# A change to a kernel

A Trainium2 kernel in raw Bass for eight cores. Each change is traced through the code before it is run; then its result is given, and at the end why.

## The inputs

From the reference program:

~~~python
D_MODEL = 1024
BATCH = 8
SEQ = 8192
DEPTH = 1
DEC_BATCH = 16
DEC_SEQ = 32
CHUNK = 64
D_MIX = D_MODEL
D_POOL = D_MIX // 2
D_HG = D_MIX - D_POOL
POOL_WINDOWS = (2, 4, 8, 16)
N_POOL_GROUPS = len(POOL_WINDOWS)
POOL_GROUP = D_POOL // N_POOL_GROUPS
POOL_HIST = max(POOL_WINDOWS) - 1
HG_HEAD_DIM = 128
HG_HEADS = D_HG // HG_HEAD_DIM
D_IN = D_POOL + 4 * D_HG
D_FF = -(-8 * D_MODEL // (3 * 256)) * 256
EPS = 1e-6
def setup_inputs(seed: int = 0) -> dict:
    key = jax.random.key(seed)
    ks = jax.random.split(key, 20)
    f32 = jnp.float32
    def nrm(k, shape, scale):
        return jax.random.normal(k, shape, f32) * scale
    return {
        "x_prompt": nrm(ks[0], (BATCH, SEQ, D_MODEL), 1.0),
        "x_sample": nrm(ks[1], (DEC_BATCH, DEC_SEQ, D_MODEL), 1.0),
        "cache_pool": nrm(ks[2], (DEPTH, DEC_BATCH, POOL_HIST, D_POOL), 1.0),
        "state_hgrn": nrm(ks[3], (DEPTH, DEC_BATCH, HG_HEADS, HG_HEAD_DIM, HG_HEAD_DIM), 0.5),
        "g_pre_mix": 1.0 + nrm(ks[4], (DEPTH, D_MODEL), 0.05),
        "w_in": nrm(ks[5], (DEPTH, D_MODEL, D_IN), D_MODEL ** -0.5),
        "w_pool": nrm(ks[6], (DEPTH, N_POOL_GROUPS, POOL_GROUP, POOL_GROUP), POOL_GROUP ** -0.5),
        "pool_scale": 1.0 + nrm(ks[7], (DEPTH, D_POOL), 0.05),
        "lb_logits": nrm(ks[8], (DEPTH + 1, D_HG), 0.5),
        "g_hg_norm": 1.0 + nrm(ks[9], (DEPTH, HG_HEAD_DIM), 0.05),
        "w_out": nrm(ks[10], (DEPTH, D_MIX, D_MODEL), D_MIX ** -0.5),
        "g_post_mix": 1.0 + nrm(ks[11], (DEPTH, D_MODEL), 0.05),
        "g_pre_ffn": 1.0 + nrm(ks[12], (DEPTH, D_MODEL), 0.05),
        "w_gate": nrm(ks[13], (DEPTH, D_MODEL, D_FF), D_MODEL ** -0.5),
        "w_up": nrm(ks[14], (DEPTH, D_MODEL, D_FF), D_MODEL ** -0.5),
        "w_down": nrm(ks[15], (DEPTH, D_FF, D_MODEL), D_FF ** -0.5),
        "g_post_ffn": 1.0 + nrm(ks[16], (DEPTH, D_MODEL), 0.05),
    }
~~~

## The kernel

This version passes the check below. Parts that the changes do not touch are left out, as marked.

~~~python
from contextlib import ExitStack
import numpy as np
import concourse.bass as bass
import concourse.mybir as mybir
from concourse.bass_utils import run_bass_kernel_spmd
F32 = mybir.dt.float32
BF16 = mybir.dt.bfloat16
AF = mybir.ActivationFunctionType
ALU = mybir.AluOpType
D = 1024
DIN = 2560
DFF = 2816
NFC = DFF // 128
SEQ = 8192
TT = 512
NT_FULL = SEQ // TT
CH = 32
EPS = 1e-6
NSLOT = 4
# ... lines 20 to 22 left out
RD = float(D) ** 0.5
RH = float(128) ** 0.5
# ... lines 25 to 29 left out
    maskneg = np.where((s // CH == t // CH) & (s <= t), -1.0, 0.0).astype(np.float32)
    band = np.zeros((128, 4, 128), np.float32)
    band0 = np.zeros((128, 4, 128), np.float32)
    bandp = np.zeros((128, 4, 16), np.float32)
# ... lines 34 to 39 left out
    bands_s = np.zeros((64, 2, 4, 64), np.float32)
# ... lines 41 to 50 left out
def ns(t):
    return 1 if t == 0 else 4
def pt(t):
    return 64 if t == 0 else 128
def tk(t):
# ... lines 56 to 61 stand in the diff
def w_units(t, b):
    if b in ("q", "f"):
        return [("W", t, b, i) for i in range(4)]
# ... lines 65 to 78 stand in the diff
    cast = [("N1C", t, j) for j in range(ns(t))]
    tr = [("N1T", t, j) for j in range(ns(t))]
# ... lines 81 to 85 left out
    return out
# ... lines 87 to 93 stand in the diff
        side.setdefault(int(first + k * step), []).extend(it)
def merge(main, side):
    out = []
    for k, it in enumerate(main):
        out.append(it)
        out += side.get(k, [])
    for k in sorted(side):
        if k >= len(main):
# ... lines 102 to 174 stand in the diff
    for fc in range(NFC):
# ... lines 176 to 179 left out
    side = {}
    t1, t2 = p + 1, p + 2
# ... lines 182 to 194 left out
    if t2 <= NT:
        side.setdefault(2, []).append(("XL", t2))
# ... lines 197 to 205 stand in the diff
    t1, t2 = p + 1, p + 2
    main = []
    side = {}
# ... lines 209 to 216 stand in the diff
            side.setdefault(2 * j + 5, []).append(("N2S", t1, j))
            side.setdefault(2 * j + 7, []).append(("N2C", t1, j))
# ... lines 219 to 221 left out
    for k, (nh, b) in enumerate(((0, 0), (0, 1), (0, 2), (1, 0), (1, 1), (1, 2))):
# ... lines 223 to 230 left out
        for j in range(4):
# ... lines 232 to 236 left out
            if b == 2 and nh == 1:
# ... lines 238 to 244 stand in the diff
    return merge(main, side)
# ... lines 246 to 250 left out
    if it[0] in ("G", "U"):
# ... lines 252 to 255 left out
def place_blocks(items):
    num, keys, begin, end = {}, [], [], []
    for i, it in enumerate(items):
# ... lines 259 to 267 left out
    ins = {}
    for n, (key, rep) in enumerate(keys):
        free = end[n - NSLOT] + 1 if n >= NSLOT else 0
        assert free <= begin[n], (n, key, free, begin[n])
        if 2 <= n < NSLOT:
# ... lines 273 to 280 stand in the diff
    out = []
    for i, it in enumerate(items):
# ... lines 283 to 297 left out
    def wait_ge(self, sem, val):
        if val > self.top.get(sem.name, 0):
            self.top[sem.name] = val
            self.h.wait_ge(sem, val)
def build_program(NT=NT_FULL):
# ... lines 303 to 310 left out
    def sb(name, shape, dt):
        return stack.enter_context(nc.sbuf_tensor(name, list(shape), dt))
# ... lines 313 to 318 left out
    gpre_d = din("g_pre_mix", [D])
    win_d = din("w_in", [D, DIN])
    wpool_d = din("w_pool", [4, 128, 128])
    pscale_d = din("pool_scale", [512])
    lbl_d = din("lb_logits", [2, 512])
    ghg_d = din("g_hg_norm", [128])
    wout_d = din("w_out", [D, D])
    gpm_d = din("g_post_mix", [D])
    gffn_d = din("g_pre_ffn", [D])
# ... lines 328 to 331 left out
    cid_d = din("c_ident", [128, 128])
    cmk_d = din("c_maskneg", [128, 128])
    cbd_d = din("c_band", [128, 512])
    cb0_d = din("c_band0", [128, 512])
    cbp_d = din("c_bandp", [128, 64])
    cbs_d = din("c_bands_s", [64, 512])
# ... lines 338 to 347 left out
    xb = [sb(f"xb{i}", [128, 4, D], F32) for i in range(3)]
# ... lines 349 to 355 left out
    sgg_p = sb("sgg", [128, 4, 512], BF16)
    ufp = sb("ufp", [128, 512], F32)
# ... lines 358 to 364 stand in the diff
    dec_p = sb("dec", [128, 4, 16], F32)
    dec_s = sb("dec_s", [128, 4, 2], F32)
    attm = sb("attm", [128, 4, 128], BF16)
    yhg = sb("yhg", [128, 512], BF16)
    yT_p = sb("yT", [128, 8, TT], BF16)
    hT_p = sb("hT", [128, NFC, TT], BF16)
# ... lines 371 to 380 stand in the diff
    band = sb("band", [128, 4, 128], BF16)
    bandp = sb("bandp", [128, 4, 16], BF16)
# ... lines 383 to 386 left out
    gpre, gffn, pscale = cst[:, 0:8], cst[:, 8:16], cst[:, 16:20]
    lbt = cst[:, 20:28].rearrange("p (a h) -> p a h", a=2)
    lbv, lc0, lc1, ghg, mhalf = cst[:, 28:32], cst[:, 32:36], cst[:, 36:40], cst[:, 40:41], cst[:, 41:45]
    def late(chunk, n):
        return hT_p[:, chunk:chunk + n, :].rearrange("p a n -> p (a n)")
    tmpw = hT_p[:, 0:4, :]
    wpT = late(4, 1).rearrange("p (g d) -> p g d", g=4)
    wpool = late(5, 1).rearrange("p (g d) -> p g d", g=4)
    actT_s = late(6, 1).rearrange("p (k n) -> p k n", k=8)
    u_s, hist, v_s, sgg_s = hT_p[0:64, 7, :], hT_p[0:64, 8, :], hT_p[0:64, 9, :], hT_p[0:64, 10, :]
    qf_s = late(11, 1)[:, 0:256].rearrange("p (h n) -> p h n", h=4)
    nkT_s = late(11, 1)[:, 256:512].rearrange("p (h n) -> p h n", h=4)
    band0 = late(12, 1).rearrange("p (g d) -> p g d", g=4)
    bands_s = late(13, 1)[0:64, :].rearrange("p (a g n) -> p a g n", a=2, g=4)
# ... lines 401 to 406 stand in the diff
    for it in items:
        k = it[0] + it[2] if it[0] == "W" else it[0]
        count[k] = count.get(k, 0) + 1
# ... lines 410 to 416 stand in the diff
        bank_prev[key] = on_bank.get(b)
        on_bank[b] = key
    for it in items:
# ... lines 420 to 423 left out
        elif k in ("G", "U"):
# ... lines 425 to 442 stand in the diff
            put(0, it)
# ... lines 444 to 450 left out
    for it in items:
        if it[0] in ("N1C", "N2C"):
# ... lines 453 to 456 left out
        if it[0] in ("N1S", "N2S", "FQ", "OS", "DQ"):
            jk_prev[it] = on_jk
            on_jk = it
    gate_no = {}
    for it in items:
# ... lines 462 to 467 stand in the diff
            ends[num[block_of(it)]] = it
# ... lines 469 to 471 left out
    for it in items:
# ... lines 473 to 481 left out
    names = ["const_dve", "const_act", "const_pool", "wpt_full", "wpt_evac",
# ... lines 483 to 495 stand in the diff
    ld_ring = [sem(f"ld_ring{i}") for i in range(NSLOT)]
# ... lines 497 to 514 left out
    def v_of(t, j):
        return v_s if t == 0 else v_bf[:, j, :]
    def sgg_of(t, j):
        return sgg_s if t == 0 else sgg_p[:, j, :]
    def qf_of(t):
        return qf_s if t == 0 else qf_p[:, :, :]
# ... lines 521 to 524 left out
    def S_of(t, c):
        return S_s[c] if t == 0 else S32[:, :, :]
# ... lines 527 to 533 stand in the diff
        return bank(key).bitcast(BF16)
# ... lines 535 to 573 left out
    def scratch(key):
# ... lines 575 to 578 left out
        if key[0] == "wgu":
# ... lines 580 to 585 stand in the diff
        return 24 + 4 * (no("OS", t, j) % 2)
    def block_no(it):
        return num[block_of(it)]
    def tensor_program(h):
        q = Mono(h)
        def take(key):
            if bank_prev[key] is not None:
                s_, v_ = evac_of(bank_prev[key])
                q.wait_ge(s_, v_)
        def weights(it):
# ... lines 596 to 601 left out
            if key[0] == "wout":
                q.wait_ge(S["fold_evac"], 4 * no("WF", key[1]))
            return ring[n % NSLOT]
        q.wait_ge(S["const_dve"], 1)
# ... lines 606 to 611 stand in the diff
            elif k == "WF":
                q.wait_ge(S["wpt_evac"], 1)
                q.wait_ge(S["ld_fold"], 16 * no("WF", it[1]))
                for g in range(4):
                    take(("WF", it[1], g))
                    h.matmul(bank(("WF", it[1], g)), wpT[:, g, :], tmpw[:, g, :], start=True, stop=True).then_inc(
                        S["fold_full"], 1)
            elif k in ("N1T", "N2T"):
                t, j = it[1], it[2]
                P = pt(t)
# ... lines 622 to 647 left out
            elif k == "E":
                t, j = it[1], it[2]
# ... lines 650 to 655 stand in the diff
                    for g in range(4):
# ... lines 657 to 681 left out
            elif k == "A":
                t, j = it[1], it[2]
# ... lines 684 to 690 stand in the diff
                    ins = h.matmul(bv[0:P, hd, 0:P], nkT_of(t)[:, hd, cols], qf_of(t)[:, hd, cols],
# ... lines 692 to 707 stand in the diff
                P = pt(t)
                q.wait_ge(S["a_evac"], no("A", t, j))
                q.wait_ge(S["wv_evac"], no("W", t, "v", j))
                take(it)
                bv = bank(it).rearrange("p (h v) -> p h v", h=4)
                for hd in range(4):
                    ins = h.matmul(bv[0:P, hd, :], attm[0:P, hd, 0:P], v_of(t, j)[0:P, hd * 128:(hd + 1) * 128],
# ... lines 715 to 732 stand in the diff
                P = pt(t)
                q.wait_ge(S["oy_done"], no("OY", t, j))
# ... lines 735 to 749 left out
                ins.then_inc(S["f_full"], 1)
            elif k in ("G", "U"):
                t, fc = it[1], it[2]
                T = tk(t)
                q.wait_ge(S["n2t_evac"], no("N2T", t, ns(t) - 1))
                sv = weights(it)[:].rearrange("p (a k n) -> p a k n", a=2, k=8)
                take(it)
                lo = (fc % 2) * 128
                for kc in range(8):
# ... lines 759 to 775 left out
    def scalar_program(h):
# ... lines 777 to 781 left out
        def free_xn(it):
            prev = xn_prev[it]
# ... lines 784 to 794 stand in the diff
                                       scale=pscale[:, g:g + 1])
# ... lines 796 to 818 left out
            elif k == "W":
# ... lines 820 to 822 left out
                if b == "q":
# ... lines 824 to 832 stand in the diff
                    if t == 0 or (t == NT and i == 3):
                        if t > 0:
                            q.wait_ge(S["st_misc"], 64)
                        h.activation(ufp[0:P, :], bank(it)[0:P, :], AF.Copy).then_inc(S["ufp_done"], 1)
# ... lines 837 to 855 left out
            elif k == "SB":
                c = it[2]
                q.wait_ge(S["ld_sh"], 32)
                h.activation(Sbf[c][:, :, :], S_s[c], AF.Copy).then_inc(S["sb_bf"], 1)
            elif k == "S" and it[1] > 0:
# ... lines 861 to 876 stand in the diff
                    ins = h.activation(junk[0:P, hd * 128:(hd + 1) * 128], bv[0:P, hd, :], AF.Square,
# ... lines 878 to 916 left out
            elif k == "DQ":
# ... lines 918 to 923 left out
                h.activation(junk[0:P, 0:512], bank(key)[0:P, :], AF.Square, accum_out=stat_of(t)[0:P, col:col + 1]).then_inc(
# ... lines 925 to 949 stand in the diff
            elif k in ("N1T", "N2T"):
# ... lines 951 to 956 left out
                h.tensor_tensor(dst[:, :, j * 128:j * 128 + P],
                                bank16(it).rearrange("p (c t) -> p c t", t=128)[:, :, 0:P],
                                g8.unsqueeze(2).to_broadcast([128, 8, P]), ALU.mult).then_inc(S[a + "_evac"], 1)
# ... lines 960 to 968 stand in the diff
                h.tensor_scalar(f[:, 0:T], f[:, 0:T], lc1[:, hd:hd + 1], lc0[:, hd:hd + 1], ALU.mult, ALU.add).then_inc(
                    S["ga_f"], 1)
                q.wait_ge(S["ga_f"], gn + 1)
                if gn > 0:
# ... lines 973 to 991 stand in the diff
            elif k == "A":
# ... lines 993 to 1006 stand in the diff
                elif chunk(t, j, c) > 0:
                    q.wait_ge(S["s_mul"], no(*it) - 1)
                    q.wait_ge(S["s_bf"], chunk(t, j, c))
                cg = 4 * j + c
                h.tensor_tensor(Sx, Sx, bank(("P", t, j, c)).rearrange("p (h v) -> p h v", h=4), ALU.subtract).then_inc(
                    S["s_sub"], 1)
# ... lines 1013 to 1058 left out
            elif k == "DQ":
# ... lines 1060 to 1063 left out
                if nh == 0:
# ... lines 1065 to 1067 left out
                    else:
                        q.wait_ge(S["f_x"], no("FR", min(t + 1, NT), 3))
                        if t >= 2:
                            q.wait_ge(S["d_x"], no("DX", t - 1, j))
                        dst = fb[:, j, :]
                    h.tensor_tensor(dst[0:P, :], bank(key)[0:P, :], gpf_bc[0:P, 0:512], ALU.mult).then_inc(
                        S["d_evac"], 1)
# ... lines 1075 to 1080 stand in the diff
                        S["d_evac"], 1)
# ... lines 1082 to 1091 left out
    def gpsimd_program(h):
# ... lines 1093 to 1098 left out
        h.memset(hist32, 0.0).then_inc(S["hist_zero"], 1)
        h.memset(mhalf, -0.5)
# ... lines 1101 to 1111 stand in the diff
                sv = ring[s][:]
# ... lines 1113 to 1128 left out
                elif key[0] == "wdn":
                    nh, b = key[1]
                    nf = nfc_of(b)
                    h.dma_start(out=sv[:, 0:nf * 512].rearrange("p (k n) -> p k n", k=nf),
                                in_=wd_d[b * 1024:b * 1024 + nf * 128, nh * 512:(nh + 1) * 512].rearrange(
                                    "(k p) n -> p k n", p=128)).then_inc(ld_cast[s], 16)
                else:
                    cols = slice(key[1] * 512, (key[1] + 1) * 512)
                    if key[1] == 1:
                        q.wait_ge(S["fold_full"], 4)
                    h.dma_start(out=tmpw, in_=wout_d[0:512, cols].rearrange("(k p) n -> p k n", p=128)).then_inc(
                        S["ld_fold"], 16)
                    h.dma_start(out=sv.rearrange("p (k n) -> p k n", k=8)[:, 4:8, :],
                                in_=wout_d[512:1024, cols].rearrange("(k p) n -> p k n", p=128)).then_inc(ld_cast[s], 16)
            elif k == "N1R":
                t = it[1]
                q.wait_ge(S["n1_sq"], no("N1S", t, ns(t) - 1))
# ... lines 1146 to 1154 left out
            elif k == "OS":
# ... lines 1156 to 1169 stand in the diff
                q.wait_ge(S["d_ss"], no(*it))
                h.tensor_tensor(stat_of(t)[0:P, 60 + j:61 + j], stat_of(t)[0:P, 56 + j:57 + j], mhalf[0:P, 0:1], ALU.pow).then_inc(
                    S["d_rstd"], 1)
                q.wait_ge(S["d_x"], no(*it))
                if t == 0:
                    h.dma_start(out=ys_d, in_=xs_sb[:, :]).then_inc(S["st_ys"], 16)
                else:
                    r0 = (t - 1) * TT + j * 128
                    h.dma_start(out=y_d[r0:r0 + 128, :], in_=x_of(t, j)).then_inc(st_y[t % 3][j], 16)
# ... lines 1179 to 1184 stand in the diff
            h.dma_start(out=dst, in_=src, allow_slow_non_contiguous=True).then_inc(S["ld_const"], 16)
        q.wait_ge(S["hist_zero"], 1)
        for c in range(2):
            h.dma_start(out=hist32[32 * c + 17:32 * c + 32, :], in_=cpool_d[c]).then_inc(S["ld_cpool"], 16)
# ... lines 1189 to 1191 left out
        for it in items:
# ... lines 1193 to 1213 left out
            elif k == "XL":
# ... lines 1215 to 1222 stand in the diff
            elif k == "SO":
                c = it[2]
                q.wait_ge(S["s_mul"], no("S", 0, 0, c))
                h.dma_start(out=nhs_d[c].rearrange("h k v -> k h v"), in_=S_s[c]).then_inc(S["st_misc"], 16)
# ... lines 1227 to 1237 left out
        q.wait_ge(S["st_misc"], 96)
        q.wait_ge(S["st_ys"], 16)
        for t in range(max(NT - 2, 1), NT + 1):
            for j in range(4):
# ... lines 1242 to 1253 stand in the diff
        def _(h):
# ... lines 1255 to 1276 left out
    consts = make_consts()
# ... lines 1278 to 1303 left out
~~~

## The check

Each version is built for the chip and then run in the instruction-level simulator with its race detector on. The run must end, and the outputs must be finite and agree with the reference within bounds. A version can fail by a data race, a semaphore race, a deadlock, NaN or inf, wrong values, a read of memory that it has not written, or a refusal by the build. The simulator fills memory that was never written with NaN and refuses most reads of bytes that still belong to an earlier tile.

## Change 1, to the kernel above

~~~diff
--- before.py
+++ after.py
@@ -56,6 +56,8 @@
     return 64 if t == 0 else TT
 def ncj(t):
     return pt(t) // CH
+def pair_of(t, k):
+    return range(2 * k, 2 * k + 2)
 def nfc_of(b):
     return 8 if b < 2 else 6
 WB = {"u": 0, "q": 1, "f": 2, "v": 3, "g": 4}
@@ -65,14 +67,10 @@
     return [("W", t, b, j) for j in range(ns(t))]
 def sub_pieces(t, j):
     if t == 0:
-        return [[("A", 0, 0), ("P", 0, 0, 0), ("P", 0, 0, 1)], [("S", 0, 0, 0), ("S", 0, 0, 1), ("O", 0, 0)],
-                [("Q", 0, 0, 0), ("Q", 0, 0, 1), ("OS", 0, 0)]]
-    out = [[("A", t, j), ("P", t, j, 0)], [("P", t, j, 1), ("S", t, j, 0)], [("O", t, j), ("Q", t, j, 0)],
-           [("P", t, j, 2), ("S", t, j, 1)], [("Q", t, j, 1)], [("P", t, j, 3), ("S", t, j, 2)],
-           [("Q", t, j, 2)], [("S", t, j, 3)], [("Q", t, j, 3), ("OS", t, j)]]
-    if t == 1 and j == 0:
-        out[2] = [("O", t, j)]
-    return out
+        return [[("A", 0, 0), ("P", 0, 0, 0)], [("S", 0, 0, 0), ("S", 0, 0, 1), ("O", 0, 0)],
+                [("Q", 0, 0), ("OS", 0, 0)]]
+    return [[("A", t, j), ("P", t, j, 0)], [("S", t, j, 0)], [], [("S", t, j, 1), ("P", t, j, 1)], [],
+            [("S", t, j, 2), ("O", t, j)], [], [("Q", t, j), ("S", t, j, 3)], [("OS", t, j)]]
 def norm1(t):
     out = [[("N1S", t, j)] for j in range(ns(t))]
     out += [[("N1R", t)]]
@@ -87,7 +85,7 @@
 def gates(t):
     out = []
     for h in range(4):
-        out += [[("GA", t, h)], [("GB", t, h)]]
+        out += [[("GA", t, h), ("GM", t, h)], [("GB", t, h)]]
     return out
 def spread(side, items, first, step):
     for k, it in enumerate(items):
@@ -102,73 +100,90 @@
             out += side[k]
     return out
 def mix2(t):
-    out = []
-    for j in range(ns(t)):
-        out.append([("E", t, j)])
-    for j in range(ns(t)):
-        out.append([("NK", t, j)])
+    out = [[("NK", t, 0)]]
     for j in range(ns(t)):
         pieces = sub_pieces(t, j)
         if j > 0:
             pieces[2] = pieces[2] + [("OY", t, j - 1)]
             pieces[4] = pieces[4] + [("TL", t, j - 1)]
+        if j + 1 < ns(t):
+            pieces[6] = pieces[6] + [("NK", t, j + 1)]
+        pieces[7] = pieces[7] + [("E", t, j)]
         out += pieces
+    out += [[], [], [("OY", t, ns(t) - 1)], [], [("TL", t, ns(t) - 1)]]
     return out
 def plan_start():
-    out = [("WPT",), ("N1S", 0, 0), ("N1R", 0), ("N1C", 0, 0), ("N1T", 0, 0)]
+    out = [("N1S", 0, 0), ("N1R", 0), ("N1C", 0, 0), ("N1T", 0, 0)]
     for grp in norm1(1):
         out += grp
-    out += w_units(0, "q") + w_units(1, "q")
+    out += [("LB",), ("WPT",)]
     for i in range(4):
         out += [("W", 0, "f", i), ("GA", 0, i), ("GB", 0, i)]
     for i in range(4):
         out += [("W", 1, "f", i), ("GA", 1, i), ("GB", 1, i)]
+    for t in (0, 1):
+        for i in range(4):
+            out += [("W", t, "q", i), ("GM", t, i)]
     out += w_units(0, "v") + w_units(1, "v")
-    out += [("NK", 0, 0), ("SB", 0, 0), ("SB", 0, 1)]
-    subs0 = sub_pieces(0, 0)
+    out += [("SB", 0, 0), ("SB", 0, 1), ("NK", 0, 0), ("NK", 1, 0)]
+    sub_s = sub_pieces(0, 0)
     subs = [sub_pieces(1, j) for j in range(4)]
     wg = w_units(0, "g") + w_units(1, "g")
     wu = w_units(0, "u") + w_units(1, "u")
-    for grp in subs0:
-        out += grp
-    out += [("SO", 0, 0), ("SO", 0, 1)]
-    out += [("NK", 1, j) for j in range(4)]
+    out += sub_s[0]
     for k, grp in enumerate(subs[0]):
         out += grp
+        if k == 0:
+            out += sub_s[1]
+        if k == 1:
+            out += sub_s[2]
+        if k == 3:
+            out += [("SO", 0, 0), ("SO", 0, 1), ("OY", 0, 0)]
+        if k == 4:
+            out += [("TL", 0, 0)]
         if k < 5:
             out.append(wg[k])
-    out += [("OY", 0, 0), ("TL", 0, 0)]
+        if k == 6:
+            out.append(("NK", 1, 1))
     for k, grp in enumerate(subs[1]):
         out += grp
-        if k == 1:
+        if k == 2:
             out.append(("OY", 1, 0))
-        if k == 3:
+        if k == 4:
             out.append(("TL", 1, 0))
         if k < 5:
             out.append(wu[k])
-    out += [("UO", 0), ("E", 0, 0)]
+        if k == 6:
+            out.append(("NK", 1, 2))
+    out += [("UO", 0), ("HI",), ("E", 0, 0)]
     for k, grp in enumerate(subs[2]):
         out += grp
-        if k == 1:
+        if k == 2:
             out.append(("OY", 1, 1))
-        if k == 3:
+        if k == 4:
             out.append(("TL", 1, 1))
-        if k < 4:
-            out.append(("E", 1, k))
+        if k == 6:
+            out.append(("NK", 1, 3))
+        if k == 8:
+            out.append(("WF", 0))
+        if k in (1, 3, 5, 7):
+            out.append(("E", 1, k // 2))
     out += [("GAIN",)]
     for k, grp in enumerate(subs[3]):
         out += grp
-        if k == 1:
+        if k == 2:
             out.append(("OY", 1, 2))
-        if k == 3:
+        if k == 4:
             out.append(("TL", 1, 2))
+        if k == 6:
+            out.append(("WF", 1))
     out += [("F", 0, 0, 0), ("F", 0, 0, 1), ("FQ", 0, 0), ("OY", 1, 3), ("FR", 0, 0)]
-    out += [("F", 1, 0, 0), ("F", 1, 0, 1), ("FQ", 1, 0), ("N2S", 0, 0), ("TL", 1, 3)]
-    out += [("F", 1, 1, 0), ("F", 1, 1, 1), ("FQ", 1, 1), ("N2C", 0, 0), ("FR", 1, 0)]
-    out += [("F", 1, 2, 0), ("F", 1, 2, 1), ("FQ", 1, 2), ("N2T", 0, 0), ("N2S", 1, 0), ("FR", 1, 1)]
-    out += [("F", 1, 3, 0), ("F", 1, 3, 1), ("FQ", 1, 3), ("N2S", 1, 1), ("N2C", 1, 0), ("FR", 1, 2), ("N2T", 1, 0),
-            ("N2C", 1, 1), ("N2S", 1, 2), ("FR", 1, 3), ("N2T", 1, 1), ("N2C", 1, 2), ("N2S", 1, 3), ("N2T", 1, 2),
-            ("N2C", 1, 3), ("N2T", 1, 3)]
+    out += [("F", 1, 1, 0), ("F", 1, 1, 1), ("FQ", 1, 1), ("N2S", 0, 0), ("TL", 1, 3)]
+    out += [("F", 1, 0, 0), ("F", 1, 0, 1), ("FQ", 1, 0), ("N2C", 0, 0), ("FR", 1, 1)]
+    out += [("F", 1, 3, 0), ("F", 1, 3, 1), ("FQ", 1, 3), ("N2T", 0, 0), ("N2S", 1, 1), ("FR", 1, 0)]
+    out += [("F", 1, 2, 0), ("F", 1, 2, 1), ("FQ", 1, 2), ("N2S", 1, 0), ("N2C", 1, 1), ("FR", 1, 3), ("N2T", 1, 1),
+            ("N2C", 1, 0), ("N2S", 1, 3), ("FR", 1, 2), ("N2T", 1, 0), ("N2C", 1, 3), ("N2S", 1, 2), ("N2T", 1, 3),
+            ("N2C", 1, 2), ("N2T", 1, 2)]
     return out
 def plan_a(p, NT):
     main = []
@@ -197,9 +212,9 @@
         for j in range(4):
             side.setdefault((18 + 2 * j) * per, []).append(("N1S", t2, j))
         side.setdefault(25 * per, []).append(("N1R", t2))
-        for k, hs in enumerate((28, 29, 34, 38)):
+        for k, hs in enumerate((26, 28, 33, 36)):
             side.setdefault(hs * per, []).append(("N1C", t2, k))
-        for k, hs in enumerate((32, 37, 40, 42)):
+        for k, hs in enumerate((30, 34, 37, 43)):
             side.setdefault(hs * per, []).append(("N1T", t2, k))
     return merge(main, side)
 def plan_b(p, NT):
@@ -209,8 +224,6 @@
     if t1 <= NT:
         for j in range(4):
             main += [("F", t1, j, 0), ("F", t1, j, 1)]
-        side.setdefault(0, []).append(("OY", t1, 3))
-        side.setdefault(4, []).append(("TL", t1, 3))
         for j in range(4):
             side.setdefault(2 * j + 1, []).append(("FQ", t1, j))
             side.setdefault(2 * j + 3, []).append(("FR", t1, j))
@@ -238,7 +251,7 @@
                 side.setdefault(len(main) - 1, []).append(("DX", p, j))
             if wb == "f":
                 at = len(main) - 1 + 2 * j
-                side.setdefault(at, []).append(("GA", t2, j))
+                side.setdefault(at, []).extend([("GA", t2, j), ("GM", t2, j)])
                 side.setdefault(at + 2, []).append(("GB", t2, j))
     if withw and t2 == NT:
         side.setdefault(len(main), []).append(("UO", t2))
@@ -273,8 +286,6 @@
             free = items.index(("N1R", 1)) + 1
         if rep == 1:
             ins.setdefault(free, []).append(("LC", n))
-            if key[0] == "wout":
-                ins.setdefault(free, []).append(("WF", key[1]))
             ins.setdefault(begin[n], []).append(("ST", n))
         else:
             ins.setdefault(free, []).append(("LR", n))
@@ -358,7 +369,6 @@
     th = [sb(f"th{i}", [128, TT], F32) for i in range(3)]
     tR = sb("tR", [128, TT], F32)
     tE1 = sb("tE1", [128, TT], F32)
-    tE2 = sb("tE2", [128, TT], F32)
     qf_p = sb("qf", [128, 4, TT], BF16)
     nkT_p = sb("nkT", [128, 4, TT], BF16)
     nk = sb("nk", [128, 4, 512], BF16)
@@ -371,10 +381,11 @@
     hT_s = sb("hT_s", [128, NFC, 64], BF16)
     sgate = [sb(f"sgate{i}", [128, TT], BF16) for i in range(2)]
     S32 = sb("S32", [128, 4, 128], F32)
-    Sbf = [sb(f"Sbf{i}", [128, 4, 128], BF16) for i in range(2)]
+    Sbf = [sb(f"Sbf{i}", [128, 4, 128], BF16) for i in range(4)]
     ring = [sb(f"ring{i}", [128, 4096], BF16) for i in range(NSLOT)]
     fb = sb("fb", [128, 4, 512], F32)
     fb1 = sb("fb1", [128, 512], F32)
+    tE2 = fb1
     junk = sb("junk", [128, D], BF16)
     ident = sb("ident", [128, 128], BF16)
     maskneg = sb("maskneg", [128, 128], F32)
@@ -401,6 +412,7 @@
     S_s = [late(14 + 2 * c, 2).bitcast(F32).rearrange("p (h n) -> p h n", h=4) for c in range(2)]
     hist32 = late(18, 2).bitcast(F32)[0:64, :]
     stc = xb[2]
+    cE_s = late(20, 2).bitcast(F32)
     psum = stack.enter_context(nc.psum_tensor("psum", [128, 8, 512], F32))
     items, num, blocks = place_blocks(plan(NT))
     count, where = {}, {}
@@ -410,7 +422,7 @@
         where[it] = count[k]
     def no(*it):
         return where[it]
-    rotation = {"F": 0, "W": 0, "GU": 0, "P": 0, "O": 0}
+    rotation = {"W": 0, "GU": 0, "P": 0}
     bank_of, bank_prev, on_bank = {}, {}, {}
     def put(b, key):
         bank_of[key] = b
@@ -425,18 +437,17 @@
             put(rotation["GU"] % 3, it)
             rotation["GU"] += 1
         elif k == "O":
-            put(3 + rotation["O"] % 2, it)
-            rotation["O"] += 1
+            put(3, it)
         elif k == "P":
-            put(6 + rotation["P"] % 2, it)
-            rotation["P"] += 1
+            for c in pair_of(it[1], it[3]):
+                put((4, 6, 7)[rotation["P"] % 3], (k, it[1], it[2], c))
+                rotation["P"] += 1
         elif k in ("A", "E", "NK", "TL", "N1T"):
             put(5, it)
         elif k == "N2T":
             put(5 if it[1] == 2 else 5 + it[2] % 2, it)
         elif k == "F":
-            put(2 * (rotation["F"] % 2) + it[3], it)
-            rotation["F"] += it[3]
+            put(2 * (it[2] % 2) + it[3], it)
         elif k == "D" and it[3] == 0:
             put(6 if it[1] == 0 else it[4], (k, it[1], it[2], it[4]))
         elif k == "WPT":
@@ -462,6 +473,12 @@
         if it[0] == "GA":
             gate_no[it[1:]] = len(gate_no)
     gate_key = {v: k for k, v in gate_no.items()}
+    gb_before, dx_before = {}, {}
+    ngb = ndx = 0
+    for it in items:
+        gb_before[it], dx_before[it] = ngb, ndx
+        ngb += it[0] == "GB"
+        ndx += it[0] == "DX"
     ends = {}
     for it in items:
         if block_of(it) is not None:
@@ -483,13 +500,13 @@
              "n1_sq", "n1_e", "n1_rstd", "n1_xn", "n1t_full", "n1t_evac",
              "n2_sq", "n2_e", "n2_rstd", "n2_xn", "n2t_full", "n2t_evac",
              "wq_full", "wq_evac", "wf_full", "wf_evac", "wv_full", "wv_evac", "wu_full", "wu_evac",
-             "wg_full", "wg_evac", "ga_f", "ga_r", "ga_scan", "gb_rec", "gb_nk", "gq_mul", "gq_dec",
+             "wg_full", "wg_evac", "ga_f", "ga_r", "ga_scan", "gb_rec", "gb_nk", "gq_mul", "gq_dec", "lb_done", "hist_ld",
              "e_full", "e_evac", "nk_full", "nk_evac", "a_full", "a_evac", "p_full", "o_full", "q_full",
              "s_sub", "s_mul", "s_bf", "sb_bf", "os_sq", "os_e", "os_rstd", "oy_done", "tl_full", "tl_evac",
              "f_full", "f_sq", "f_evac", "f_e", "f_rstd", "f_x", "g_full", "g_evac", "u_full", "u_hm",
              "d_full", "d_sq", "d_evac", "d_ss", "d_rstd", "d_x",
              "fold_full", "fold_evac", "ld_fold", "ufp_done", "hist_zero", "hist_done", "gain",
-             "ld_const", "ld_gain", "ld_xs", "ld_cpool", "ld_sh", "st_misc", "st_ys"]
+             "ld_ident", "ld_const", "ld_gain", "ld_xs", "ld_cpool", "ld_sh", "st_misc", "st_ys"]
     S = {n: sem(n) for n in names}
     ld_x = [[sem(f"ld_x{i}_{j}") for j in range(4)] for i in range(3)]
     st_y = [[sem(f"st_y{i}_{j}") for j in range(4)] for i in range(3)]
@@ -527,7 +544,7 @@
     def chunk(t, j, c):
         return 16 * (t - 1) + 4 * j + c
     def sb_of(t, j, c):
-        return Sbf[c] if t == 0 else Sbf[(chunk(t, j, c) - 1) % 2]
+        return Sbf[c] if t == 0 else Sbf[(chunk(t, j, c) - 1) % 4]
     def bank(key):
         return psum[:, bank_of[key], :]
     def bank16(key):
@@ -580,6 +597,18 @@
             return wgu_s[key[1]].rearrange("p a k n -> p (a k n)"), 4096
         nh, b = key[1]
         return wdn_s[nh, b, :, 0:nfc_of(b), :].rearrange("p k n -> p (k n)"), nfc_of(b) * 512
+    def f_of(t, hd):
+        if t == 0:
+            return cE_s[:, 256 + hd * 64:320 + hd * 64]
+        if t == 1:
+            return xb[0][:, 2 + hd // 2, (hd % 2) * 512:(hd % 2) * 512 + 512]
+        return th[gate_no[(t, hd)] % 3][:, :]
+    def E1_of(t, hd):
+        if t == 0:
+            return cE_s[:, hd * 64:hd * 64 + 64]
+        if t == 1:
+            return xb[0][:, hd // 2, (hd % 2) * 512:(hd % 2) * 512 + 512]
+        return tE1[:, :]
     def stat_of(t):
         return stat[:, 80:160] if t == 0 else stat[:, 0:80]
     def os_at(t, j):
@@ -606,6 +635,7 @@
         for it in items:
             k = it[0]
             if k == "WPT":
+                q.wait_ge(S["const_dve"], 2)
                 for g in range(4):
                     ins = h.transpose(bank16(it)[:, g * 128:(g + 1) * 128], wpool[:, g, :], ident[:, :])
                 ins.then_inc(S["wpt_full"], 1)
@@ -650,6 +680,7 @@
                 q.wait_ge(S["wu_evac"], no("W", t, "u", j))
                 if t == 0:
                     q.wait_ge(S["hist_done"], 1)
+                q.wait_ge(S["const_dve"], 3)
                 take(it)
                 if t == 0:
                     bv = bank(it)[:, 0:256].rearrange("p (g t) -> p g t", g=4)
@@ -684,7 +715,7 @@
                 P = pt(t)
                 cols = slice(j * 128, j * 128 + P)
                 q.wait_ge(S["gb_nk"], no("GB", t, 3))
-                q.wait_ge(S["gq_mul"], no("GA", t, 3))
+                q.wait_ge(S["gq_mul"], no("GM", t, 3))
                 take(it)
                 bv = bank(it).rearrange("p (h t) -> p h t", h=4)
                 for hd in range(4):
@@ -692,16 +723,17 @@
                                    start=True, stop=True, skip_group_check=True)
                 ins.then_inc(S["a_full"], 1)
             elif k == "P":
-                t, j, c = it[1:]
-                rows = slice(c * CH, (c + 1) * CH)
+                t, j, half = it[1:]
                 q.wait_ge(S["nk_evac"], no("NK", t, j))
                 q.wait_ge(S["wv_evac"], no("W", t, "v", j))
-                take(it)
-                bv = bank(it).rearrange("p (h v) -> p h v", h=4)
+                for c in pair_of(t, half):
+                    take(("P", t, j, c))
                 for hd in range(4):
                     hc = slice(hd * 128, (hd + 1) * 128)
-                    ins = h.matmul(bv[:, hd, :], nk[rows, j, hc], v_of(t, j)[rows, hc], start=True, stop=True,
-                                   skip_group_check=True, tile_position=(c * CH, 0))
+                    for c in pair_of(t, half):
+                        rows = slice(c * CH, (c + 1) * CH)
+                        ins = h.matmul(bank(("P", t, j, c))[:, hc], nk[rows, j, hc], v_of(t, j)[rows, hc],
+                                       start=True, stop=True, skip_group_check=True, tile_position=(c * CH, 0))
                 ins.then_inc(S["p_full"], 1)
             elif k == "O":
                 t, j = it[1], it[2]
@@ -715,18 +747,19 @@
                                    start=(hd == 0), stop=False, skip_group_check=True)
                 ins.then_inc(S["o_full"], 1)
             elif k == "Q":
-                t, j, c = it[1:]
+                t, j = it[1], it[2]
                 if t == 0:
-                    q.wait_ge(S["sb_bf"], no("SB", 0, c))
+                    q.wait_ge(S["sb_bf"], 2)
                 else:
-                    g = chunk(t, j, c) - 1
-                    q.wait_ge(S["s_bf"], g + 1)
+                    q.wait_ge(S["s_bf"], chunk(t, j, 3))
                 bv = bank(("O", t, j)).rearrange("p (h v) -> p h v", h=4)
-                tok = j * 128 + c * CH
+                live = [c for c in range(ncj(t)) if t == 0 or chunk(t, j, c) > 0]
                 for hd in range(4):
-                    ins = h.matmul(bv[c * CH:(c + 1) * CH, hd, :], qf_of(t)[:, hd, tok:tok + CH],
-                                   sb_of(t, j, c)[:, hd, :], start=False, stop=(c == ncj(t) - 1),
-                                   skip_group_check=True, tile_position=(0, c * CH))
+                    for c in live:
+                        tok = j * 128 + c * CH
+                        ins = h.matmul(bv[c * CH:(c + 1) * CH, hd, :], qf_of(t)[:, hd, tok:tok + CH],
+                                       sb_of(t, j, c)[:, hd, :], start=False, stop=True,
+                                       skip_group_check=True, tile_position=(0, c * CH))
                 ins.then_inc(S["q_full"], 1)
             elif k == "TL":
                 t, j = it[1], it[2]
@@ -784,11 +817,12 @@
             if prev is not None:
                 a = "n1t_full" if prev[0] == "N1C" else "n2t_full"
                 q.wait_ge(S[a], no(prev[0][0:2] + "T", prev[1], prev[2]))
-        q.wait_ge(S["const_dve"], 1)
-        h.activation(lbv, lbv, AF.Tanh, scale=0.5).then_inc(S["const_act"], 1)
         for it in items:
             k = it[0]
-            if k == "WPT":
+            if k == "LB":
+                q.wait_ge(S["const_dve"], 2)
+                h.activation(lbv, lbv, AF.Tanh, scale=0.5).then_inc(S["const_act"], 1)
+            elif k == "WPT":
                 q.wait_ge(S["wpt_full"], 1)
                 for g in range(4):
                     ins = h.activation(wpT[:, g, :], bank16(it)[:, g * 128:(g + 1) * 128], AF.Copy,
@@ -824,9 +858,9 @@
                     h.activation(qf_of(t)[:, i, 0:T], bank(it)[:, 0:T], AF.Silu).then_inc(S["wq_evac"], 1)
                 elif b == "f":
                     gn = gate_no[(t, i)]
-                    if gn >= 3:
+                    if gn >= 11:
                         q.wait_ge(S["gb_nk"], no("GB", *gate_key[gn - 3]))
-                    h.activation(th[gn % 3][:, 0:T], bank(it)[:, 0:T], AF.Tanh, scale=0.5).then_inc(S["wf_evac"], 1)
+                    h.activation(f_of(t, i)[:, 0:T], bank(it)[:, 0:T], AF.Tanh, scale=0.5).then_inc(S["wf_evac"], 1)
                 elif b == "v":
                     h.activation(v_of(t, i)[0:P, :], bank(it)[0:P, :], AF.Copy).then_inc(S["wv_evac"], 1)
                 elif b == "u":
@@ -861,16 +895,15 @@
                 t, j, c = it[1:]
                 g = chunk(t, j, c)
                 q.wait_ge(S["s_mul"], no(*it))
-                if g < 2:
-                    q.wait_ge(S["q_full"], no("Q", 0, 0, g))
+                if g < 3:
+                    q.wait_ge(S["q_full"], no("Q", 0, 0))
                 else:
-                    pc = chunk(t, j, c) - 1
-                    q.wait_ge(S["q_full"], no("Q", 1 + pc // 16, pc % 16 // 4, pc % 4))
-                h.activation(Sbf[g % 2][:, :, :], S32[:, :, :], AF.Copy).then_inc(S["s_bf"], 1)
+                    q.wait_ge(S["q_full"], no("Q", 1 + (g - 3) // 16, (g - 3) % 16 // 4))
+                h.activation(Sbf[g % 4][:, :, :], S32[:, :, :], AF.Copy).then_inc(S["s_bf"], 1)
             elif k == "OS":
                 t, j = it[1], it[2]
                 P = pt(t)
-                q.wait_ge(S["q_full"], no("Q", t, j, ncj(t) - 1))
+                q.wait_ge(S["q_full"], no("Q", t, j))
                 free_junk(it)
                 bv = bank(("O", t, j)).rearrange("p (h v) -> p h v", h=4)
                 for hd in range(4):
@@ -925,25 +958,29 @@
                     S["d_sq"], 1)
     def vector_program(h):
         q = Mono(h)
-        q.wait_ge(S["ld_const"], 16 * NCONST)
+        q.wait_ge(S["ld_ident"], 32)
         h.tensor_copy(ident[:, :], stc[:, 0, 0:128])
-        h.tensor_copy(wpool.rearrange("p g d -> p (g d)"), stc[:, 0, 512:1024])
-        h.tensor_copy(band[:].rearrange("p g t -> p (g t)"), stc[:, 1, 0:512])
-        h.tensor_copy(band0.rearrange("p g t -> p (g t)"), stc[:, 1, 512:1024])
-        h.tensor_copy(bandp[:].rearrange("p g t -> p (g t)"), stc[:, 2, 0:64])
-        h.tensor_copy(bands_s.rearrange("p a g t -> p (a g t)"), stc[0:64, 2, 512:1024])
-        h.tensor_scalar(gpre, gpre, RD, None, ALU.mult)
-        h.tensor_scalar(gffn, gffn, RD, None, ALU.mult)
-        h.tensor_scalar(ghg, ghg, RH, None, ALU.mult)
-        h.tensor_tensor(lbv, lbt[:, 0, :], lbt[:, 1, :], ALU.subtract).then_inc(S["const_dve"], 1)
-        q.wait_ge(S["const_act"], 1)
+        h.tensor_scalar(gpre, gpre, RD, None, ALU.mult).then_inc(S["const_dve"], 1)
+        q.wait_ge(S["const_dve"], 1)
         q.wait_ge(S["const_pool"], 1)
-        h.tensor_scalar(lc1, lbv, -0.25, 0.25, ALU.mult, ALU.add)
-        h.tensor_scalar(lc0, lbv, 0.25, 0.75, ALU.mult, ALU.add).then_inc(S["const_dve"], 1)
-        q.wait_ge(S["const_dve"], 2)
         for it in items:
             k = it[0]
-            if k == "GAIN":
+            if k == "LB":
+                q.wait_ge(S["ld_const"], 16 * NCONST)
+                h.tensor_copy(wpool.rearrange("p g d -> p (g d)"), stc[:, 0, 512:1024])
+                h.tensor_scalar(gffn, gffn, RD, None, ALU.mult)
+                h.tensor_scalar(ghg, ghg, RH, None, ALU.mult)
+                h.tensor_tensor(lbv, lbt[:, 0, :], lbt[:, 1, :], ALU.subtract).then_inc(S["const_dve"], 1)
+                h.tensor_copy(band[:].rearrange("p g t -> p (g t)"), stc[:, 1, 0:512])
+                h.tensor_copy(band0.rearrange("p g t -> p (g t)"), stc[:, 1, 512:1024])
+                h.tensor_copy(bandp[:].rearrange("p g t -> p (g t)"), stc[:, 2, 0:64])
+                h.tensor_copy(bands_s.rearrange("p a g t -> p (a g t)"), stc[0:64, 2, 512:1024]).then_inc(
+                    S["const_dve"], 1)
+                q.wait_ge(S["const_act"], 1)
+                h.tensor_scalar(lc1, lbv, -0.25, 0.25, ALU.mult, ALU.add)
+                h.tensor_scalar(lc0, lbv, 0.25, 0.75, ALU.mult, ALU.add).then_inc(S["lb_done"], 1)
+                q.wait_ge(S["lb_done"], 1)
+            elif k == "GAIN":
                 q.wait_ge(S["ld_gain"], 32)
                 h.tensor_scalar(gpm_bc[:, :], gpm_bc[:, :], RD, None, ALU.mult)
                 h.tensor_scalar(gpf_bc[:, :], gpf_bc[:, :], RD, None, ALU.mult).then_inc(S["gain"], 1)
@@ -960,9 +997,8 @@
             elif k == "GA":
                 t, hd = it[1], it[2]
                 T = tk(t)
-                n = T // CH
                 gn = gate_no[(t, hd)]
-                f = th[gn % 3]
+                f, E1 = f_of(t, hd), E1_of(t, hd)
                 r3 = tR[:, 0:T].rearrange("p (c t) -> p c t", t=CH)
                 f3 = f[:, 0:T].rearrange("p (c t) -> p c t", t=CH)
                 q.wait_ge(S["wf_evac"], no("W", t, "f", hd))
@@ -973,19 +1009,21 @@
                     q.wait_ge(S["ga_scan"], gn)
                 h.tensor_copy(r3[:, :, 0:1], f3[:, :, 0:1]).then_inc(S["ga_r"], 1)
                 q.wait_ge(S["ga_r"], gn + 1)
-                if gn > 0:
+                if t >= 2:
                     q.wait_ge(S["gq_dec"], gn)
                     q.wait_ge(S["gb_rec"], gn)
-                h.tensor_tensor_scan(tE1[:, 0:T], f[:, 0:T], tR[:, 0:T], 0.0, ALU.mult, ALU.max).then_inc(S["ga_scan"], 1)
+                h.tensor_tensor_scan(E1[:, 0:T], f[:, 0:T], tR[:, 0:T], 0.0, ALU.mult, ALU.max).then_inc(S["ga_scan"], 1)
             elif k == "GB":
                 t, hd = it[1], it[2]
                 T = tk(t)
                 gn = gate_no[(t, hd)]
-                f = th[gn % 3]
+                f, E1 = f_of(t, hd), E1_of(t, hd)
                 q.wait_ge(S["ga_scan"], gn + 1)
                 if gn > 0:
                     q.wait_ge(S["gb_nk"], gn)
-                h.reciprocal(tE2[:, 0:T], tE1[:, 0:T]).then_inc(S["gb_rec"], 1)
+                if dx_before[it] > 0:
+                    q.wait_ge(S["d_x"], dx_before[it])
+                h.reciprocal(tE2[:, 0:T], E1[:, 0:T]).then_inc(S["gb_rec"], 1)
                 q.wait_ge(S["gb_rec"], gn + 1)
                 h.scalar_tensor_tensor(nkT_of(t)[:, hd, 0:T], f[:, 0:T], 1.0, tE2[:, 0:T], ALU.subtract,
                                        ALU.mult).then_inc(S["gb_nk"], 1)
@@ -993,14 +1031,16 @@
                 t, j = it[1], it[2]
                 P = pt(t)
                 q.wait_ge(S["a_full"], no(*it))
+                if no(*it) > 1:
+                    q.wait_ge(S["o_full"], no(*it) - 1)
                 h.tensor_tensor(attm[0:P, :, 0:P], bank(it).rearrange("p (h t) -> p h t", h=4)[0:P, :, 0:P],
                                 maskneg[0:P, 0:P].unsqueeze(1).to_broadcast([P, 4, P]), ALU.mult).then_inc(
                                     S["a_evac"], 1)
             elif k == "S":
                 t, j, c = it[1:]
                 Sx = S_of(t, c)
-                q.wait_ge(S["p_full"], no("P", t, j, c))
-                q.wait_ge(S["gq_dec"], no("GA", t, 3))
+                q.wait_ge(S["p_full"], no("P", t, j, c // 2))
+                q.wait_ge(S["gq_dec"], no("GM", t, 3))
                 if t == 0:
                     q.wait_ge(S["ld_sh"], 32)
                     q.wait_ge(S["sb_bf"], no("SB", 0, c))
@@ -1075,6 +1115,7 @@
                 else:
                     h.tensor_scalar(stat_of(t)[0:P, 56 + j:57 + j], stat_of(t)[0:P, 48 + 2 * j:49 + 2 * j],
                                     stat_of(t)[0:P, 49 + 2 * j:50 + 2 * j], DEPS, ALU.add, ALU.add).then_inc(S["d_ss"], 1)
+                    q.wait_ge(S["gb_nk"], gb_before[it])
                     if no("DX", t, j) > 1:
                         q.wait_ge(S["d_x"], no("DX", t, j) - 1)
                     h.tensor_tensor(fb1[0:P, :], bank(key)[0:P, :], gpf_bc[0:P, 512:1024], ALU.mult).then_inc(
@@ -1101,11 +1142,12 @@
         h.memset(tR[:, :], 0.0)
         h.memset(S32[:, :, :], 0.0).then_inc(S["const_pool"], 1)
         q.wait_ge(S["const_pool"], 1)
-        q.wait_ge(S["ld_cpool"], 32)
-        h.tensor_copy(hist, hist32).then_inc(S["hist_done"], 1)
         for it in items:
             k = it[0]
-            if k == "LC":
+            if k == "HI":
+                q.wait_ge(S["ld_cpool"], 32)
+                h.tensor_copy(hist, hist32).then_inc(S["hist_done"], 1)
+            elif k == "LC":
                 n = it[1]
                 key = blocks[n][0]
                 s = n % NSLOT
@@ -1156,14 +1198,15 @@
                 t, j = it[1], it[2]
                 q.wait_ge(S["os_sq"], no(*it))
                 rstd(t, os_at(t, j), 40 + os_at(t, j), 48 + os_at(t, j), 4, HEPS, S["os_e"], no(*it), S["os_rstd"])
-            elif k == "GA":
+            elif k == "GM":
                 t, hd = it[1], it[2]
                 T = tk(t)
-                q.wait_ge(S["ga_scan"], no(*it))
+                E1 = E1_of(t, hd)
+                q.wait_ge(S["ga_scan"], no("GA", t, hd))
                 q.wait_ge(S["wq_evac"], no("W", t, "q", hd))
-                h.tensor_tensor(qf_of(t)[:, hd, 0:T], qf_of(t)[:, hd, 0:T], tE1[:, 0:T], ALU.mult).then_inc(S["gq_mul"], 1)
+                h.tensor_tensor(qf_of(t)[:, hd, 0:T], qf_of(t)[:, hd, 0:T], E1[:, 0:T], ALU.mult).then_inc(S["gq_mul"], 1)
                 h.tensor_copy(dec_of(t)[:, hd, 0:T // CH],
-                              tE1[:, 0:T].rearrange("p (c t) -> p c t", t=CH)[:, :, CH - 1]).then_inc(S["gq_dec"], 1)
+                              E1[:, 0:T].rearrange("p (c t) -> p c t", t=CH)[:, :, CH - 1]).then_inc(S["gq_dec"], 1)
             elif k == "DX":
                 t, j = it[1], it[2]
                 P = pt(t)
@@ -1179,6 +1222,9 @@
     def sync_program(h):
         q = Mono(h)
         h.dma_start(out=xs_sb[:, :], in_=xs_d).then_inc(S["ld_xs"], 16)
+        h.dma_start(out=stc[:, 0, 0:128], in_=cid_d).then_inc(S["ld_ident"], 16)
+        h.dma_start(out=gpre, in_=gpre_d.rearrange("(k p) -> p k", p=128), allow_slow_non_contiguous=True).then_inc(
+            S["ld_ident"], 16)
         for j in range(4):
             h.dma_start(out=x_of(1, j), in_=x_d[j * 128:(j + 1) * 128, :]).then_inc(ld_x[1][j], 16)
         for dst, src in consts:
@@ -1215,8 +1261,11 @@
                 t = it[1]
                 for j in range(4):
                     if t == 2:
-                        q.wait_ge(S["const_dve"], 1)
-                    elif t > 3:
+                        q.wait_ge(S["const_dve"], 3)
+                    elif t == 3:
+                        q.wait_ge(S["gq_dec"], no("GM", 1, 3))
+                        q.wait_ge(S["gb_nk"], no("GB", 1, 3))
+                    else:
                         q.wait_ge(st_y[t % 3][j], 16 * x_turn(t - 3))
                     r0 = (t - 1) * TT + j * 128
                     h.dma_start(out=x_of(t, j), in_=x_d[r0:r0 + 128, :]).then_inc(ld_x[t % 3][j], 16)
@@ -1242,12 +1291,11 @@
                 q.wait_ge(st_y[t % 3][j], 16 * x_turn(t))
         for s in range(NSLOT):
             q.wait_ge(st_ring[s], 16 * store_cnt[s])
-    consts = [(stc[:, 0, 0:128], cid_d), (maskneg[:, :], cmk_d), (stc[:, 1, 0:512], cbd_d),
-              (stc[:, 1, 512:1024], cb0_d), (stc[:, 2, 0:64], cbp_d), (stc[0:64, 2, 512:1024], cbs_d),
+    consts = [(gffn, gffn_d.rearrange("(k p) -> p k", p=128)), (lbt, lbl_d.rearrange("r (h p) -> p r h", p=128)),
+              (pscale, pscale_d.rearrange("(g p) -> p g", p=128)), (ghg, ghg_d.rearrange("(p a) -> p a", a=1)),
               (stc[:, 0, 512:1024].rearrange("p (g d) -> p g d", g=4), wpool_d.rearrange("g c d -> c g d")),
-              (gpre, gpre_d.rearrange("(k p) -> p k", p=128)), (gffn, gffn_d.rearrange("(k p) -> p k", p=128)),
-              (pscale, pscale_d.rearrange("(g p) -> p g", p=128)), (lbt, lbl_d.rearrange("r (h p) -> p r h", p=128)),
-              (ghg, ghg_d.rearrange("(p a) -> p a", a=1))]
+              (maskneg[:, :], cmk_d), (stc[:, 1, 0:512], cbd_d), (stc[:, 1, 512:1024], cb0_d),
+              (stc[:, 2, 0:64], cbp_d), (stc[0:64, 2, 512:1024], cbs_d)]
     NCONST = len(consts)
     with nc.Block() as block:
         @block.tensor
~~~

### Trace

1. Hunks in diff order.
 - `pair_of`, `sub_pieces`: P becomes a two-chunk item, Q one item per j, and the S/O/Q order changes.
 - `gates`: a new GM item.
 - `mix2`, `plan_start`: reordered, with LB, HI and WF items. A(1,0) and P(1,0,0) are placed ahead of the sample's S and O. F, N2C and N2T of tile 1 run in the order 1, 0, 3, 2.
 - `plan_a`, `plan_b`: side slots move; OY/TL of j = 3 move into `mix2`; GM is added.
 - `place_blocks`: WF is no longer inserted here.
 - Buffers: `tE2 = fb1`, four `Sbf`, `cE_s` on hT chunks 20 and 21, and gate storage in `xb[0]` for t = 1.
 - Banks: O on 3; P rotates over (4, 6, 7); F by j.
 - `gb_before`/`dx_before`; semaphores `lb_done`, `hist_ld`, `ld_ident`.
 - Tensor: const_dve waits; P, Q and A waits.
 - Scalar: LB; `f_of`; Sbf waits.
 - Vector: constant setup split; GA/GB; the new A wait; S waits; fb1 waits.
 - Pool: HI, GM. Sync: ident loads, XL waits, const order.

2. Sbf with four slots. Scalar S writes `Sbf[g % 4]`; chunk g+1 reads `Sbf[(chunk - 1) % 4]`, the same slot. Is a slot overwritten early? For g = 3 the wait is on Q(1,0). For g = 7 the old slot value was g = 3, read by chunk 4, whose Q is (1,1); `(g - 3) % 16 // 4` = 1. For g = 19, (19-3)//16 = 1 gives Q(2,0), the reader of chunk 16. The item order puts Q before S(...,3). This closes.

3. Gate storage. For t = 0, `cE_s` is 2 × 512 bf16 = 512 fp32: E1 takes 0 to 255 and f takes 256 to 511. For t = 1, E1 takes rows 0 and 1 of `xb[0]`, f rows 2 and 3. Does XL(3) overwrite them early? It waits `gq_dec` for GM(1,3) and `gb_nk` for GB(1,3), the last readers. The th slots start at gate 8; gate 11 uses slot 2 and waits for gate 8's GB. This closes.

4. fb1 shared with tE2. GB waits `d_x` for the DX items before it, and the nh = 1 evacuation waits `gb_nk` for the GBs before it. Could a GB lie between that evacuation and its DX? The left-out lines of `plan_b` decide where block f falls, so this stays undecided.

5. P banks in the first trips. In `plan_start`, `out += sub_s[0]` gives A(0,0), P(0,0,0). Then `subs[0]` at k = 0 gives A(1,0), P(1,0,0), and only after it `if k == 0: out += sub_s[1]` gives S(0,0,0), S(0,0,1), O(0,0).
 Rotation: P(0,0,0) puts chunk 0 on bank 4 and chunk 1 on bank 6. P(1,0,0) puts chunk 0 on bank 7 and chunk 1 on `(4, 6, 7)[3 % 3]` = 4. The only item between the two P items is A(1,0), on bank 5. So `bank_prev` of ("P",1,0,1) is ("P",0,0,0).

6. What frees bank 4? The body of `evac_of` is left out, but the reader of that bank is vector's S(0,0,0), whose subtract reads `bank(("P", t, j, c))` and raises `s_sub`. A release that protects this data must come from that instruction or later. TensorE's `for c in pair_of(t, half): take(("P", t, j, c))` therefore holds P(1,0,0) until vector has executed S(0,0,0).

7. Can vector reach S(0,0,0)? Vector's items in order are A(0,0), A(1,0), S(0,0,0). A(0,0) has no = 1, so it skips the new wait. A(1,0) has no = 2 and meets `if no(*it) > 1: q.wait_ge(S["o_full"], no(*it) - 1)`, which is o_full >= 1. The first `o_full` increment is O(0,0) on TensorE.
 TensorE's items in order are A(0,0), P(0,0,0), A(1,0), P(1,0,0), O(0,0). O(0,0) stands behind P(1,0,0).

8. Does any other increment of `o_full` arrive earlier? The only one is `ins.then_inc(S["o_full"], 1)` in branch O, and no O item precedes O(0,0). Could the queues reorder past a wait? Each program issues its items in list order; the Trainium skill's TensorE page says only LDWEIGHTS is pulled ahead while MATMULs start in program order, and that VectorE is strict FIFO. `place_blocks` adds load and store items but leaves the relative order of these five. The cycle is closed: P(1,0,0) needs S(0,0,0), which stands behind A(1,0) on vector, which needs O(0,0), which stands behind P(1,0,0) on TensorE.

9. Could the dependency be avoided through the sample's chunk count? `pt(0)` = 64, CH = 32, so chunks 0 and 1 both exist, and `pair_of(0, 0)` = range(0, 2) puts both. The rotation counter starts at 0 with no earlier P item. The numbers of step 5 stand.

10. Remaining places. Tile 1's N2T order is 1, 0, 3, 2, so with N2T(0,0) = 1 the numbers are 2, 3, 4, 5. G still waits `no("N2T", t, ns(t) - 1)`, i.e. N2T(1,3) = 4, while N2T(1,2) = 5. No printed wait holds the first G of tile 1 for the evacuation of j = 2, whose columns it reads; its bank is 0, 1 or 2, which N2T does not use. This is a likely data race, but far later than step 7.

11. Startup. `ident` and `gpre` arrive under `ld_ident` >= 32 from two DMAs, so both have landed in full. The first const_dve is 1, raised by the gpre multiply; LB raises 2 and 3. Scalar LB waits 2 and raises `const_act`, for which vector waits after raising 3. There is no cycle there. In A, O and Q the accumulation has `start=(hd == 0)` on O only, and P's two row tiles write different banks, as the PSUM page's bank rule wants.

12. Weighing. The cycle of steps 5 to 8 holds on every schedule and is met early, in the first mixing step. The G wait of step 10 would surface only if execution got past it. The forecast is that TensorE stays at P(1,0,0) and vector at A(1,0), and the run stops in deadlock.

Verdict before the run: it deadlocks (chance of passing: 3 in 100).

### Result

The version deadlocked.

~~~text
DeadlockException: Deadlock detected!
simulate(): machine quiescent with 5 timeline(s) still parked — deadlock:
  Core 0: PE waits for DVE, DVE waits for PE.
  Core 0: PE is stuck at I-323 (EventSemaphore, just before kernel.py:735): s_sub (Sem145) is 0 and must be >= 1. DVE I-24454 (TensorTensor, kernel.py:1051) would add 1, but comes 6 instructions after I-24448, where DVE is stuck; 257 more instructions would add to it.
  Core 0: DVE is stuck at I-24448 (EventSemaphore, just before kernel.py:1036): o_full (Sem143) is 0 and must be >= 1. PE I-335 (Matmult, kernel.py:746) would add 1, but comes 12 instructions after I-323, where PE is stuck; 64 more instructions would add to it.
  Core 0: ACT is stuck at I-19874 (EventSemaphore, just before kernel.py:875): wg_full (Sem125) is 0 and must be >= 1. PE I-345 (Matmult, kernel.py:675) would add 1, but comes 22 instructions after I-323, where PE is stuck; 64 more instructions would add to it.
  Core 0: PL is stuck at I-29629 (EventSemaphore, just before kernel.py:1181): fold_full (Sem171) is 0 and must be >= 4. PE I-636 (Matmult, kernel.py:647) would add 1, but comes 313 instructions after I-323, where PE is stuck; 7 more instructions would add to it.
  Core 0: SP is stuck at I-31065 (EventSemaphore, just before kernel.py:1275): s_mul (Sem146) is 0 and must be >= 1. DVE I-24456 (TensorTensor, kernel.py:1054) would add 1, but comes 8 instructions after I-24448, where DVE is stuck; 257 more instructions would add to it.
~~~

## Trying a fix

Steps 5 to 8: PE's `s_sub` at I-323 and DVE's `o_full` at I-24448 form that cycle. O(0,0) must precede A(1,0). PL's `fold_full` >= 4 is another cycle: late WF(0) follows OS items behind that load. Step 10's G count, and FR's likewise, need a maximum.

~~~diff
--- before.py
+++ after.py
@@ -131,9 +131,7 @@
     wg = w_units(0, "g") + w_units(1, "g")
     wu = w_units(0, "u") + w_units(1, "u")
-    out += sub_s[0]
+    out += sub_s[0] + sub_s[1]
     for k, grp in enumerate(subs[0]):
         out += grp
-        if k == 0:
-            out += sub_s[1]
         if k == 1:
             out += sub_s[2]
@@ -286,4 +284,6 @@
             free = items.index(("N1R", 1)) + 1
         if rep == 1:
+            if key[0] == "wout" and key[1] == 1:
+                free = max(free, items.index(("WF", 0)) + 1)
             ins.setdefault(free, []).append(("LC", n))
             ins.setdefault(begin[n], []).append(("ST", n))
@@ -785,5 +785,5 @@
                 t, fc = it[1], it[2]
                 T = tk(t)
-                q.wait_ge(S["n2t_evac"], no("N2T", t, ns(t) - 1))
+                q.wait_ge(S["n2t_evac"], max(no("N2T", t, j) for j in range(ns(t))))
                 sv = weights(it)[:].rearrange("p (a k n) -> p a k n", a=2, k=8)
                 take(it)
@@ -1107,5 +1107,5 @@
                         dst = ufp
                     else:
-                        q.wait_ge(S["f_x"], no("FR", min(t + 1, NT), 3))
+                        q.wait_ge(S["f_x"], max(no("FR", min(t + 1, NT), i) for i in range(4)))
                         if t >= 2:
                             q.wait_ge(S["d_x"], no("DX", t - 1, j))
~~~

With the sample's S and O ahead of A(1,0), both PE and DVE meet their counts. The second wout load follows WF(0), so Pool serves the OS items first, and it still precedes WF(1). G waits for all four N2T evacuations. The risks are the left-out WF banks, which may meet O's open bank 3 in the fourth sub-block, and `fb1` shared with `tE2`, which step 4 left undecided. They keep the chance moderate. Chance of passing: 57 in 100.

The patched version gave wrong values.

~~~text
output 0 (8, 8192, 1024): relative error 5.218e-03 (under 2e-2 is asked for); farthest at (5, 8159, 925): -3.0008301734924316 for -3.0565104484558105
output 1 (16, 32, 1024): relative error 5.213e-03 (under 2e-2 is asked for); farthest at (1, 15, 29): -1.1469886302947998 for -1.196245551109314
output 2 (1, 8, 15, 512): relative error 2.870e-03 (under 2e-2 is asked for); farthest at (0, 0, 2, 204): 0.6791573762893677 for 0.6658892631530762
output 3 (1, 8, 4, 128, 128): relative error 3.949e-03 (under 2e-2 is asked for); farthest at (0, 3, 1, 99, 69): 1.680616855621338 for 1.6923860311508179
output 4 (1, 16, 15, 512): relative error 2.884e-03 (under 2e-2 is asked for); farthest at (0, 5, 12, 455): 2.3782804012298584 for 2.3919568061828613
output 5 (1, 16, 4, 128, 128): relative error 2.697e+01 (under 2e-2 is asked for); farthest at (0, 3, 3, 127, 31): -1679.20751953125 for -0.7393350005149841
~~~

### A second try, on top of the first

The first try removed the deadlock; a fault it hid now shows. Only output 5, the sample's state, is far off. `plan_start` puts NK(1,0) directly behind NK(0,0), before A(0,0) and P(0,0,0). For both tiles P reads `nk[rows, j, hc]` with j = 0, so they share `nk[:, 0, :]`. A(0,0) takes bank 5 from NK(1,0), so `take` holds it for that evacuation, and P(0,0,0) stands behind A(0,0): it multiplies tile 1's keys by the sample's `v`. The accesses are ordered, so no race is reported. A uses `nkT_of(t)` and Q the initial states, which agrees with output 1 being right. The change set this off; earlier NK(1,j) followed the sample's pieces. NK(1,0) has to follow P(0,0,0) and precede P(1,0,0).

~~~diff
--- before.py
+++ after.py
@@ -126,10 +126,10 @@
             out += [("W", t, "q", i), ("GM", t, i)]
     out += w_units(0, "v") + w_units(1, "v")
-    out += [("SB", 0, 0), ("SB", 0, 1), ("NK", 0, 0), ("NK", 1, 0)]
+    out += [("SB", 0, 0), ("SB", 0, 1), ("NK", 0, 0)]
     sub_s = sub_pieces(0, 0)
     subs = [sub_pieces(1, j) for j in range(4)]
     wg = w_units(0, "g") + w_units(1, "g")
     wu = w_units(0, "u") + w_units(1, "u")
-    out += sub_s[0] + sub_s[1]
+    out += sub_s[0] + sub_s[1] + [("NK", 1, 0)]
     for k, grp in enumerate(subs[0]):
         out += grp
~~~

TensorE now issues P(0,0,0) before NK(1,0), so the completion that NK(1,0)'s evacuation waits for follows P's reads of `nk`. NK(1,0) takes bank 5 after A(0,0)'s evacuation, and A(1,0) takes it next, without a cycle. NK numbers stay 1 and 2, and every later tile's P already precedes the next NK of its `j`. The other five outputs were within bounds, so the remaining risk is a left-out wait of the NK evacuation. Chance of passing: 93 in 100.

The patched version passed the check.

The run confirms the last cause: output 5 came right once NK(1,0) followed P(0,0,0); the patched version was not run on a chip. It cures the faults, giving up A(1,0) and P(1,0,0) ahead of the sample's S and O, and an earlier second `wout` load. "O(0,0) must precede A(1,0)" is too strong: ahead of P(1,0,0) suffices. "FR's likewise need a maximum" rests on left-out lines: from tile 2 on `plan_b` issues FR in the order of j, so the maximum there equals the old count. No run tested the load, G or FR hunks alone.

## Why change 1 failed

Two rules decide, both from the code, where each program walks `items` in order. An item that takes a bank has to stand behind whatever lets its reader run. The `o_full` wait guards `attm`; before change 1 every A stood behind the earlier O on PE, so `a_full` covered it, as here again.

The second rule: `nk[:, j, :]` is one buffer for all tiles, so every P that reads it has to be issued before the next NK of that j. Before change 1, all NK(1,j) came after `subs0`. Waiting for `nk_evac` of NK(0,0) as a minimum does not keep a later NK out.

A third rule concerns Pool: a load that waits for WF(0) has to stand behind what WF(0) itself needs. Formerly WF was inserted right behind its load.

A chip would hang on the first fault too: the Trainium skill's debugging page names unsatisfiable semaphore waits as a cause of hangs, and its PSUM page calls the VectorE queue strict FIFO.

The trace in hindsight. Steps 5 to 8 decided the first run and hold. The first message also confirms the release of bank 4 that step 6 inferred with `evac_of` left out.

The trace did not look at `nk`, which NK(0,0) and NK(1,0) share; that fault showed only as wrong values in the second run. It also did not follow Pool's wait for WF(0) against the OS items.

Step 10's count is in the printed code: N2T(1,3) counts 4, N2T(1,2) counts 5, and G waited for 4. No run showed that race, and the patched version waits for the maximum. Step 4 rested on left-out lines of `plan_b`; the passing run reported nothing there, which does not prove it.

To carry over. When a change reorders items, merges bank claims or adds a cross-engine wait, list each engine's items in issue order. Check that no awaited increment stands, on its own engine, behind an instruction that itself needs something the waiting engine does only after that wait, and that every reader of a shared buffer stands ahead of its next writer.
